# A change to a kernel

A Trainium2 kernel in raw Bass. Each change is traced through the code before it is run; then its result is given, and at the end why.

## The inputs

From the reference program:

~~~python
D_MODEL = 1024
BATCH = 1
SEQ = 256
DEPTH = 1
MIX_WIDTH = D_MODEL
DN_HEADS = 4
DN_HEAD_DIM = MIX_WIDTH // 2 // DN_HEADS
DN_WIDTH = DN_HEADS * DN_HEAD_DIM
CONV_WIDTH = 4
CHUNK = 64
POOL_WINDOWS = (2, 4, 8, 16)
POOL_GROUPS = len(POOL_WINDOWS)
POOL_WIDTH = MIX_WIDTH - DN_WIDTH
POOL_GROUP_DIM = POOL_WIDTH // POOL_GROUPS
IN_WIDTH = 4 * DN_WIDTH + 2 * DN_HEADS + POOL_WIDTH
PEER_HEADS = 8
N_KEYS = 128
N_EXPERTS = N_KEYS * N_KEYS
PEER_QUERY_DIM = 256
PEER_HALF = PEER_QUERY_DIM // 2
PEER_TOPK = 16
PEER_TOKEN_BLOCK = 128
EPS = 1e-6
PLE_DIM = 256
MOBA_HEADS = 8
MOBA_HEAD_DIM = D_MODEL // 16
MOBA_WIDTH = MOBA_HEADS * MOBA_HEAD_DIM
MOBA_BLOCK = 256
MOBA_TOPK = 3
MOBA_Q_CHUNK = 64
RET_HEADS = 4
RET_HEAD_DIM = D_MODEL // 8
RET_WIDTH = RET_HEADS * RET_HEAD_DIM
RET_CHUNK = 256
MIX_WIDTH_2 = MOBA_WIDTH + RET_WIDTH
IN_PROJ_WIDTH = 3 * MOBA_WIDTH + 4 * RET_WIDTH
SEQ_PAD_MULTIPLE = 256
D_FF = 2816
CONV_WIDTH_2 = 3
RMS_EPS = 1e-6
GN_EPS = 1e-5
def setup_inputs(seed=0):
    out = dict(first_inputs(seed))
    for name, value in second_inputs(seed + 1).items():
        if name != "x":
            out[name + "_2"] = value
    return out
def setup_inputs(seed=0):
    import zlib
    import numpy as np
    out = dict(_drawn_inputs(seed))
    spreads = {}
    factors = {'dn_norm_w': 3.133,
     'attn_norm_2': 3.216,
     'ret_norm_2': 7.194,
     'ffn_norm_2': 11.895,
     'conv_b_2': 31.267,
     'ple_norm_2': 200.0,
     'final_norm_2': 23.887,
     'p_2': 8.0,
     'w_ple_2': 8.0,
     'w_ple_gate_2': 8.0}
    for name, (base, spread) in spreads.items():
        noise = np.random.default_rng([zlib.crc32(name.encode()), seed]).standard_normal(out[name].shape)
        drawn = base * np.exp(spread * noise) if base else spread * noise
        out[name] = __import__('jax').numpy.asarray(drawn.astype(out[name].dtype))
    for name, factor in factors.items():
        out[name] = (out[name] * factor).astype(out[name].dtype)
    return out
~~~

## The kernel

This version passes the check below. Parts that the changes do not touch are left out, as marked.

~~~python
import concourse.bass as bass
from concourse import mybir
from contextlib import ExitStack
import numpy as np
F32 = mybir.dt.float32
F32R = mybir.dt.float32r
BF16 = mybir.dt.bfloat16
U32 = mybir.dt.uint32
ALU = mybir.AluOpType
ACT = mybir.ActivationFunctionType
AX = mybir.AxisListType
P = 128
T = 256
TB = T // P
D = 1024
KT = D // P
# ... lines 17 to 19 left out
PG = 4
NH = 8
TOPK = 16
NEG = -3.0e38
# ... lines 24 to 34 stand in the diff
N_PROJ1 = 20
W_OUT1 = W_PROJ1 + N_PROJ1
W_QUERY = W_OUT1 + KT
N_QUERY = 2 * NH
W_EXP = W_QUERY + N_QUERY
N_EXP = P
W_UP = W_EXP + N_EXP
# ... lines 42 to 52 left out
LEAD = 3
assert N_TILES % 4 == 0
CV = {}
_c = 0
for _n, _w in (("norm_mix", KT), ("conv", 48), ("dn_norm", 1), ("pool_scale", PG), ("norm_ffn", KT), ("norm_mid", KT),
               ("attn_norm", KT), ("ret_norm", RH), ("ffn_norm", KT), ("conv2", 3 * FF), ("conv2_b", FF),
               ("ple_norm", KT), ("final_norm", KT)):
# ... lines 60 to 72 stand in the diff
    ctx = ExitStack()
    with ctx:
        s = {n: ctx.enter_context(nc.semaphore("s_" + n)) for n in SEMS}
        top = [-(-nc.sbuf_base // 32) * 32]
        slab = ctx.enter_context(nc.sbuf_tensor("slab", [P, (nc.sbuf_bytes_remaining - 64) // 4], F32))
        def place(name, shape, dt=F32, at=None):
            size = int(np.prod(shape)) * (2 if dt == BF16 else 4)
            size = -(-size // 32) * 32
            if at is None:
                at, top[0] = top[0], top[0] + size
            else:
                at[0], at = at[0] + size, at[0]
            return nc.alloc_sbuf_tensor_at(name, [P] + list(shape), dt, offset=at)
# ... lines 86 to 90 left out
        ident = place("ident", [P])
# ... lines 92 to 94 left out
        small = top[0]
        x = place("x", [KT, T])
        pf = place("pf", [2, T])
        aux_end = top[0]
# ... lines 99 to 110 stand in the diff
        end = top[0]
        assert end <= nc.sbuf_usable_end, end
        a = [arena]
        h32 = place("h32", [KT, T], at=a)
        sq = place("sq", [KT, T], at=a)
# ... lines 116 to 144 left out
        X = place("X", I8, at=a)
# ... lines 146 to 158 left out
        gw_hi = place("gw_hi", [KT, 8], F32R, at=a)
        gw_lo = place("gw_lo", [KT, 8], F32R, at=a)
# ... lines 161 to 165 left out
        for n, w in (("ba", 16), ("beta", 8), ("nbeta", 8), ("t1", 8), ("t2", 8), ("e", 8), ("l", 8), ("ea", 4),
                     ("g", 8), ("gc", 8), ("egc", 4), ("bg", 4), ("kd", 4),
                     ("qk_ms", 16), ("qk_r", 16), ("o_ms", 8), ("o_r", 8)):
            col[n] = tok[:, c:c + w]
            c += w
        a = [common]
# ... lines 172 to 194 stand in the diff
        rgs = place("rgs", [RH, T], at=a)
        vv = place("vv", [TB, D], at=a)
        cs2 = place("cs2", [RH * 3 * P + 3 * P], at=a)
# ... lines 198 to 211 left out
        mix2 = place("mix2", [KT, T], at=a)
        fu = place("fu", [2, T], at=a)
        fg = place("fg", [2, T], at=a)
        gs = place("gs", [KT, T], at=a)
        pt = place("pt", [2, T], at=a)
# ... lines 217 to 227 stand in the diff
            return ap.unsqueeze(2).to_broadcast([P, ap.shape[1], n])
        def m3(ap, n):
            return ap.unsqueeze(1).to_broadcast([P, n, ap.shape[1]])
# ... lines 231 to 234 left out
        def _(sp):
# ... lines 236 to 240 left out
            with sp.Fori(1, N_TILES // 4) as i:
                for p in range(2):
                    sp.wait_ge(s["w_hi"], i * 4 + (2 * p - 2))
                    sp.wait_ge(s["w_lo"], i * 4 + (2 * p - 2))
                    sp.dma_start(raw[:, p, :], wts[bass.ds(i * 2 + p, 1), :, :].rearrange("a p n -> p (a n)"))\
                      .then_inc(rs[p], 16)
            for q in range(4):
                sp.wait_ge(s["norm_h"], 24 + q + 1)
# ... lines 249 to 251 left out
        def _(pl):
            pl.dma_start(ident[:, :], c1[:, 11 * P + PG * T:12 * P + PG * T]).then_inc(s["ident_in"], 16)
            pl.dma_start(gw[:, :, :], gate_w).then_inc(s["gate_w_in"], 16)
# ... lines 255 to 268 stand in the diff
        def split_hi(act, u, j, quad=None):
            if quad is None:
                if u >= N_TILES:
                    return
                act.wait_ge((s["raw0"], s["raw1"])[j // 2], 16 * (u // 4 + 1))
                if u >= RING:
                    act.wait_ge(s["w_used"], u - RING + 1)
            else:
                act.wait_ge((s["raw0"], s["raw1"])[j // 2], quad * 16 + 16)
                act.wait_ge(s["w_used"], quad * 4 + (j - RING + 1))
            nc.scalar.activation(whi[:, j, :], raw_tile(j // 2, j % 2), ACT.Copy).then_inc(s["w_hi"], 1)
        def split_lo(dve, u, j, quad=None):
            if quad is None:
                if u >= N_TILES:
                    return
                dve.wait_ge(s["w_hi"], u + 1)
                if u >= RING:
                    dve.wait_ge(s["w_used"], u - RING + 1)
            else:
                dve.wait_ge(s["w_hi"], quad * 4 + (j + 1))
                dve.wait_ge(s["w_used"], quad * 4 + (j - RING + 1))
            nc.vector.tensor_tensor(wlo[:, j, :], raw_tile(j // 2, j % 2), whi[:, j, :].bitcast(F32),
                                    ALU.subtract).then_inc(s["w_lo"], 1)
# ... lines 292 to 349 left out
                nc.vector.tensor_tensor(sq[:, 0, :], sq[:, 0, :], sq[:, 1, :], ALU.add).then_inc(s["sq_sum"], 1)
# ... lines 351 to 370 left out
        def norm_dve(dve, ch, i, first=1):
# ... lines 372 to 378 left out
                    nc.vector.tensor_copy(pair(x, q), accumulated(q)).then_inc(s["x_got"], 1)
# ... lines 380 to 421 left out
        def _(pe):
            tm = nc.tensor.matmul
# ... lines 424 to 542 left out
            for h in range(DH):
                o = bank(6, P, base=h * T + P)
                tm(o, S1[:, h, :], qd[:, h, :], start=True, stop=False)
                tm(o, Wv[:, DH + h, :], attnT[:, DH + h, :], start=False, stop=True).then_inc(s["o_ps"], 1)
# ... lines 547 to 560 left out
            for n in range(KT):
                pe.wait_ge(s["w_lo"], W_OUT1 + n + 1)
                if n >= 2:
                    pe.wait_ge(s["evac"], W_OUT1 + n - 1)
                gemm_tile(pe, n % RING, bank(n % 2, T), 1 if n == 0 else None)
            def seed(*banks):
                for b0 in banks:
                    m = tm(bank(4 + b0, 512), ident[:, :], x[:, 2 * b0:2 * b0 + 2, :],
                           start=True, stop=False, skip_group_check=True)
                return m
            seed(0, 1)
            square_sum(pe, 1)
# ... lines 573 to 579 stand in the diff
                           start=True, stop=True)
                m.then_inc(s["sc_ps"], 1)
            for j in range(4):
                pe.wait_ge(s["w_lo"], W_QUERY + j + 1)
                pe.wait_ge(s["evac"], W_QUERY + j - 1)
                gemm_tile(pe, j, bank(j % 2, T), 2 if j == 0 else None)
                if j >= 1:
                    pe.wait_ge(s["evac"], W_QUERY + j)
                    if j >= 3:
                        pe.wait_ge(s["scores"], j - 2)
                    scores(j - 1, kk[:, j - 1, :])
            with pe.Fori(1, N_QUERY // 4) as i:
                for j in range(4):
                    pe.wait_ge(s["w_lo"], i * 4 + (W_QUERY + j + 1))
                    pe.wait_ge(s["evac"], i * 4 + (W_QUERY + j - 1))
                    gemm_tile(pe, j, bank(j % 2, T))
                    pe.wait_ge(s["evac"], i * 4 + (W_QUERY + j))
                    pe.wait_ge(s["scores"], i * 4 + (j - 2))
                    scores((j - 1) % 4, kk[:, bass.ds(i * 4 + (j - 1), 1), :].rearrange("p a n -> p (a n)"))
            pe.wait_ge(s["evac"], W_EXP)
            pe.wait_ge(s["scores"], N_QUERY - 2)
            scores(3, kk[:, N_QUERY - 1, :])
            def hidden(j, r):
                gemm_tile(pe, j, bank(r, T))
            for n in range(4):
                pe.wait_ge(s["w_lo"], W_EXP + n + 1)
# ... lines 606 to 680 stand in the diff
                if k % 2 == 0:
                    pe.wait_ge(s["operand"], 4 * 3 + k // 2 + 1)
                j = u % 4
                for tb in range(TB):
                    for half in range(2):
                        m = products(bank(2 * tb + half, 512), ahi[:, k, tb * P:(tb + 1) * P],
                                     alo[:, k, tb * P:(tb + 1) * P], whi[:, j, half * 512:(half + 1) * 512],
                                     wlo[:, j, half * 512:(half + 1) * 512], k == 0, k == KT - 1)
                m.then_inc(s["w_used"], 1)
                if k == 3:
                    pe.wait_ge(s["x_got"], 4)
# ... lines 692 to 694 left out
            for n in range(N_QK2):
                pe.wait_ge(s["w_lo"], W_QK2 + n + 1)
# ... lines 697 to 705 left out
            def att_scores(h):
                r0, jt = MD * (h % 2), h // 2
                rows_ = slice(r0, r0 + MD)
                if h >= 2:
                    pe.wait_ge(s["s_max"], h - 1)
# ... lines 711 to 812 left out
        def _(act):
# ... lines 814 to 898 left out
            for j in range(4):
                hi_for(W_QUERY + j)
                act.wait_ge(s["w_used"], W_QUERY + j + 1)
                A(qs[:, j, :], bank(j % 2, T), ACT.Copy).then_inc(s["evac"], 1)
                if j:
                    act.wait_ge(s["sc_ps"], j)
                    A(sc[:, :, j - 1, :], bank(2 + (j - 1) % 2, T).rearrange("p (b n) -> p b n", b=TB), ACT.Copy)\
                        .then_inc(s["scores"], 1)
            with act.Fori(1, N_QUERY // 4) as i:
                for j in range(4):
                    split_hi(act, None, (j + LEAD) % 4, i + (W_QUERY // 4 + (1 if j + LEAD >= 4 else 0)))
                    act.wait_ge(s["w_used"], i * 4 + (W_QUERY + j + 1))
                    act.wait_ge(s["sc_ps"], i * 4 + (j - 3))
                    A(qs[:, j, :], bank(j % 2, T), ACT.Copy).then_inc(s["evac"], 1)
                    act.wait_ge(s["sc_ps"], i * 4 + j)
                    A(sc[:, :, bass.ds(i * 4 + (j - 1), 1), :].rearrange("p b a n -> p b (a n)"),
# ... lines 915 to 975 stand in the diff
                squares(act, 2, q)
            hi_for(W_V2)
# ... lines 978 to 989 left out
            act.wait_ge(s["w_used"], W_QK2)
            act.wait_ge(s["scale_ok"], 1)
# ... lines 992 to 997 left out
            def att_pt(h):
# ... lines 999 to 1001 left out
                A(pT[:, h % 2, :], bank(4 + h % 2, 3 * P), ACT.Copy).then_inc(s["pt_sb"], 1)
            def att_exp(h):
                act.wait_ge(s["s_max"], h + 1)
# ... lines 1005 to 1067 left out
        def _(dve):
# ... lines 1069 to 1076 left out
            def lo_for(u):
                split_lo(dve, u + LEAD, (u + LEAD) % 4)
# ... lines 1079 to 1081 left out
            V.tensor_tensor(gw_lo[:, :, :], gw[:, :, :], gw_hi[:, :, :].bitcast(F32), ALU.subtract).then_inc(s["gw_lo"], 1)
# ... lines 1083 to 1093 left out
                    V.tensor_copy(ba[0:8, :], bank(3, T, base=T)[0:8, :]).then_inc(s["ba_sb"], 1)
# ... lines 1095 to 1162 left out
            for l in range(1, 7):
# ... lines 1164 to 1181 left out
                if l == 5:
                    V.tensor_tensor(pa[:, :, PAD:], pa[:, :, PAD:], pp[:, :, PAD:], ALU.subtract).then_inc(s["pooled"], 1)
            dve.wait_ge(s["vn_ps"], 1)
            dve.wait_ge(s["w_sb"], 2)
            V.tensor_tensor(of(Wv, 1), of(Wv, 1), i4(4)[:, 0:DH, :], ALU.subtract).then_inc(s["vn_sb"], 1)
# ... lines 1187 to 1189 left out
            V.tensor_scalar(col["o_ms"], bank(2, NI), 1.0 / P, EPS, ALU.mult, ALU.add).then_inc(s["o_ms"], 1)
            dve.wait_ge(s["o_sqrt"], 1)
            V.reciprocal(col["o_r"], col["o_r"]).then_inc(s["o_rn"], 1)
# ... lines 1193 to 1201 left out
            for n in range(KT):
                u = W_OUT1 + n
                lo_for(u)
                dve.wait_ge(s["w_used"], u + 1)
                V.tensor_tensor(x[:, n, :], x[:, n, :], bank(n % 2, T), ALU.add).then_inc(s["evac"], 1)
# ... lines 1207 to 1367 stand in the diff
                for k in (2 * q, 2 * q + 1):
                    m = V.tensor_scalar(h32[:, k, :], bank(4, T, base=k * T), wm[:, k:k + 1], None, ALU.mult)
                m.then_inc(s["norm_h"], 1)
# ... lines 1371 to 1376 left out
            for q in range(4):
                V.tensor_copy(pair(x, q), accumulated(q)).then_inc(s["x_got"], 1)
            for u in range(W_V2 + 1, W_V2 + 4):
                lo_for(u)
            def norm_inverse(i):
                dve.wait_ge(s["ssq"], i + 1)
                V.tensor_scalar(rms[:, :], bank(6, TB), 1.0 / D, EPS, ALU.mult, ALU.add).then_inc(s["norm_ms"], 1)
                dve.wait_ge(s["norm_sqrt"], i + 1)
                V.reciprocal(rms[:, :], rstd[:, :]).then_inc(s["norm_r"], 1)
                dve.wait_ge(s["norm_r"], i + 1)
# ... lines 1387 to 1389 left out
            dve.wait_ge(s["norm_bc"], 3)
            dve.wait_ge(s["x_got"], 4)
            ch(V.tensor_copy(r_row[:, :], bank(7, T)))
            for q in range(4):
# ... lines 1394 to 1396 left out
                m.then_inc(s["norm_h"], 1)
# ... lines 1398 to 1404 left out
            V.tensor_tensor(r_row[:, :], r_row[:, :], bank(7, T), ALU.mult).then_inc(s["scale_ok"], 1)
# ... lines 1406 to 1432 left out
                V.tensor_scalar(mx[:, h, 2:4], mx[:, h, 0:2], -(MD ** -0.5), None, ALU.mult).then_inc(s["s_max"], 1)
# ... lines 1434 to 1463 left out
            V.tensor_tensor(ro[:, :, :], ro[:, :, :], b3(rst[:, 2, :], P), ALU.mult).then_inc(s["r_norm"], 1)
# ... lines 1465 to 1509 left out
            for n in range(KT):
# ... lines 1511 to 1513 left out
                V.tensor_tensor(x[:, n, :], x[:, n, :], gs[:, n, :], ALU.add).then_inc(s["ple_add"], 1)
# ... lines 1515 to 1534 left out
def constants():
    i = np.arange(P)
    low = np.float32(-1e30)
    blk = lambda l: ((i[:, None] >> (l + 1)) == (i[None, :] >> (l + 1))) & (((i[:, None] >> l) & 1) == 1) \
        & (((i[None, :] >> l) & 1) == 0)
    c1 = [i[:, None] <= i[None, :], np.where(i[:, None] > i[None, :], 0, low), blk(0)] + [blk(l).T for l in range(7)]
# ... lines 1541 to 1547 stand in the diff
        log_g = np.log(1.0 - 2.0 ** (-5.0 - r))
        d = np.where(q >= k, np.exp(log_g * np.maximum(q - k, 0)), 0.0) * P ** -0.5
        ret += [d[0:P, :], d[P:, P:]]
    dist = np.where(q <= k, (q - k).astype(np.float64), -1e30)
    c2 = np.concatenate(ret + [dist[0:P, 0:P], dist[P:, :]], axis=1).astype(np.float32)
    return c1, c2
def kernel(**a):
# ... lines 1555 to 1558 left out
    c1, c2 = constants()
# ... lines 1560 to 1598 left out
    got = run(nc, [{"in_" + n: v for n, v in arrays.items()}], core_ids=[0]).results[0]["out_0_dram"]
    return np.ascontiguousarray(got.transpose(1, 0, 2).reshape(D, T).T).reshape(1, T, D)
~~~

## The check

Each version is built for the chip and then run in the instruction-level simulator with its race detector on. The run must end, and the outputs must be finite and agree with the reference within bounds. A version can fail by a data race, a semaphore race, a deadlock, NaN or inf, wrong values, a read of memory that it has not written, or a refusal by the build. The simulator fills memory that was never written with NaN and refuses most reads of bytes that still belong to an earlier tile.

## Change 1, to the kernel above

~~~diff
--- before.py
+++ after.py
@@ -24,11 +24,8 @@
 EPS = 1e-6
 MH, MD = 8, 64
 RH = 4
-EVERY_A, EVERY_B = 8, 4
-CHOSEN_AT = 60
-CV_AT = 48
-GT = 4
-N_GROUPS = T // GT
+BEAT = 1.5
+EXP_AT = (0, 8, 20, 32, 44, 56, 68, 80)
 FF = 2816 // P
 PAD = 16
 W_PROJ1 = 0
@@ -60,13 +57,13 @@
     CV[_n] = _c
     _c += _w
 N_CV = _c
-SEMS = """ba_row ba_sb gw_hi gw_lo scale_ok sq_sum key_eq key_mul x_got r_norm rt_ps ident_in norm_r norm_bc qk_rn
+SEMS = """ba_row ba_sb gw_hi gw_lo scale_ok sq_sum x_got r_norm rt_ps ident_in norm_r norm_bc qk_rn
 qk_bc o_rn o_bc k_used tt_ok attn_ready x_in vec_in c1_in gate_w_in row_in wpool_in keys_in c2_in ple_in
 out_done dve_step ones_ready w_hi w_lo w_used raw0 raw1 x_sq ssq norm_ms norm_sqrt norm_h src_hi operand
 evac conv_done silu_done qk_sq qk_ss qk_ms qk_sqrt qk_norm ba gate_in gate_sig gate_e gate_l gate_ea
 g_ready gb gsub gexp kk qkt kvt kv_ready An_ready AnT AnT_sb amt U U_sb Tp w_ps w_sb kcd_ps kcd_sb s1_ps
 s1_sb vn_ps vn_sb o_ps o_sq o_ss o_ms o_sqrt mix_dn pooled pool_ps mix_pool sc_ps scores seeded cv_ready
-cv_exp cf_ready topk idxT idxT_sb gate_parts oh_eq oh1 g_ps g_mul gelu p_hi p_split s_ps s_max s_exp
+cv_exp zero_ok zeroed count_in pick scat gd0 gd1 g_mul gelu p_hi p_split s_ps s_max s_exp
 s_norm pt_ps pt_sb ao_ps ao_sb v_sb rs_ps rs_sb ro_ps rxc r_sq r_ms r_sqrt mix_ret evac2 rg_done ff_conv
 ff_gelu ff_mul ff_hi ff_split ple_gate ple_hi ple_op ple_add""".split()
 def program(nc, x_t, vecs, wts, c1, gate_w, rows, w_pool, keys, c2, ple_t, out):
@@ -99,12 +96,23 @@
         phi = place("phi", [2, T], F32R)
         plo = place("plo", [2, T], F32R)
         aux = [small]
-        kT = place("kT", [2, T], BF16, at=aux)
-        gT = place("gT", [3, T], BF16, at=aux)
-        iota = place("iota", [P, GT], BF16, at=aux)
-        oh2 = place("oh2", [2, P, GT], BF16, at=aux)
-        oheq = place("oheq", [2, N_EXP // 2, GT], BF16, at=aux)
-        oh1 = place("oh1", [2, 3, N_EXP // 2, GT], BF16, at=aux)
+        v16 = place("v16", [TB, 2, TOPK], at=aux)
+        i16 = place("i16", [TB, 2, TOPK], U32, at=aux)
+        i16f = place("i16f", [TB, 2, TOPK], at=aux)
+        cand = place("cand", [TB, TOPK * TOPK], at=aux)
+        cv = place("cv", [2, TB, TOPK], at=aux)
+        ci = place("ci", [TB, TOPK], U32, at=aux)
+        cj = place("cj", [2, TB, TOPK], U32, at=aux)
+        cf = place("cf", [2, TB, TOPK], at=aux)
+        eq = place("eq", [TB, TOPK, TOPK], at=aux)
+        key = place("key", [2, TB, TOPK], at=aux)
+        gsum = place("gsum", [3, TB], at=aux)
+        gate = place("gate", [TB, NH, TOPK], at=aux)
+        spot = place("spot", [TB, NH, TOPK], U32, at=aux)
+        count = place("count", [TOPK + TB], at=aux)
+        assert aux[0] <= small + 4 * KT * T
+        aux = [small]
+        gd = place("gd", [2, 4, T], at=aux)
         assert aux[0] <= aux_end
         arena = top[0]
         ea = place("ea", [N_EXP, T])
@@ -172,23 +180,9 @@
         qs = place("qs", [4, T], at=a)
         kk = place("kk", [2 * NH, P], at=a)
         assert a[0] <= arena + 4 * T * N_EXP // 2
-        a = [arena + 4 * T * N_EXP // 2]
-        b = list(a)
+        sc_at = N_EXP - 4 * NH // 2
+        a = [arena + 4 * T * sc_at]
         sc = place("sc", [TB, 2 * NH, P], at=a)
-        eq0 = place("eq0", [TB * NH, TOPK, TOPK], at=b)
-        eq1 = place("eq1", [TB * NH, TOPK, TOPK], at=b)
-        cand = place("cand", [TB * NH, TOPK * TOPK], at=a)
-        v16 = place("v16", [TB, 2 * NH, TOPK], at=a)
-        i16 = place("i16", [TB, 2 * NH, TOPK], U32, at=a)
-        i16f = place("i16f", [TB, 2 * NH, TOPK], at=a)
-        cv = place("cv", [TB * NH, TOPK], at=a)
-        ci = place("ci", [TB * NH, TOPK], U32, at=a)
-        cj = place("cj", [2, TB * NH * TOPK], U32, at=a)
-        cf = place("cf", [2, TB * NH * TOPK], at=a)
-        gates = place("gates", [3, TB, P], at=a)
-        gsum = place("gsum", [2, TB * NH], at=a)
-        iota16 = place("iota16", [P], at=a)
-        grest = place("grest", [T], at=a)
         assert a[0] <= end
         a = [common]
         qk2 = place("qk2", [16, T], at=a)
@@ -217,11 +211,11 @@
         pthi = place("pthi", [2, T], F32R, at=a)
         ptlo = place("ptlo", [2, T], F32R, at=a)
         assert a[0] <= end
+        dense = nc.dram_tensor("gates_dense", (N_EXP * P * T, 1), F32).ap()
         ps = ctx.enter_context(nc.psum_tensor("ps", [P, 8, 512], F32))
         flat = ps[:, :, :].rearrange("p b n -> p (b n)")
         def bank(b0, n, base=0):
             return flat[:, b0 * 512 + base:b0 * 512 + base + n]
-        i16s = i16f[:, :, :, :].rearrange("p b (h c) k -> p (b h) c k", c=2)
         def vcol(name, j=0):
             return vec[:, CV[name] + j:CV[name] + j + 1]
         def b3(ap, n):
@@ -255,14 +249,36 @@
             pl.dma_start(row[:, :], rows.partition_broadcast(P)).then_inc(s["row_in"], 16)
             pl.dma_start(cst[:, :], c1[:, 0:11 * P + PG * T]).then_inc(s["c1_in"], 16)
             pl.dma_start(wp[:, :, :], w_pool).then_inc(s["wpool_in"], 16)
+            blank = pf[:, :, :].rearrange("p a t -> p (a t)")
+            nc.gpsimd.memset(blank, 0.0).then_inc(s["zero_ok"], 1)
+            pl.wait_ge(s["zero_ok"], 1)
+            rows_ = dense.rearrange("(p a b) o -> p a (b o)", p=P, b=2 * T)
+            n_rows = rows_.shape[1] // 4
+            for part in range(4):
+                pl.wait_ge(s["evac"], 4 * part + 2)
+                pl.dma_start(rows_[:, part * n_rows:(part + 1) * n_rows, :], m3(blank, n_rows)).then_inc(s["zeroed"], 16)
             pl.wait_ge(s["operand"], 8)
             pl.dma_start(kk[:, :, :], keys).then_inc(s["keys_in"], 16)
-            pl.dma_start(iota16[:, :], c1[:, 12 * P + PG * T:13 * P + PG * T]).then_inc(s["keys_in"], 16)
-            for half_, e in ((0, eq0), (1, eq1)):
-                pl.wait_ge(s["key_eq"], half_ + 1)
-                nc.gpsimd.tensor_tensor(e[:, :, :, :], e[:, :, :, :],
-                                        i16s[:, :, half_, :].unsqueeze(2).to_broadcast([P, TB * NH, TOPK, TOPK]),
-                                        ALU.mult).then_inc(s["key_mul"], 1)
+            pl.wait_ge(s["seeded"], 1)
+            pl.wait_ge(s["norm_h"], 8)
+            pl.dma_start(count[:, :], c1[:, 12 * P + PG * T:12 * P + PG * T + TOPK + TB]).then_inc(s["count_in"], 16)
+            pl.wait_ge(s["zeroed"], 64)
+            for h in range(NH):
+                pl.wait_ge(s["pick"], h + 1)
+                if h:
+                    pl.wait_ge(s["scat"], 16 * TB * TOPK * h)
+                for tb in range(TB):
+                    for k in range(TOPK):
+                        pl.indirect_dma_start(
+                            out=dense, out_offset=bass.IndirectOffsetOnAxis(ap=spot[:, tb, h, k:k + 1], axis=0),
+                            in_=gate[:, tb, h, k:k + 1], in_offset=None, compute_op=ALU.add).then_inc(s["scat"], 16)
+            pl.wait_ge(s["scat"], 16 * TB * TOPK * NH)
+            by_tile = dense.rearrange("(n p t) o -> p n (t o)", p=P, t=T)
+            for quad in range(N_EXP // 4):
+                if quad >= 2:
+                    pl.wait_ge(s["g_mul"], 4 * (quad - 1))
+                pl.dma_start(gd[:, quad % 2, :, :], by_tile[:, 4 * quad:4 * quad + 4, :])\
+                  .then_inc((s["gd0"], s["gd1"])[quad % 2], 16)
             pl.wait_ge(s["p_split"], N_EXP)
             pl.dma_start(cs2[:, :], c2).then_inc(s["c2_in"], 16)
             pl.dma_start(pt[:, :, :], ple_t).then_inc(s["ple_in"], 16)
@@ -573,7 +589,7 @@
             seed(2)
             norm_row(pe, 1)
             seed(3).then_inc(s["seeded"], 1)
-            pe.wait_ge(s["keys_in"], 32)
+            pe.wait_ge(s["keys_in"], 16)
             def scores(slot, key):
                 for tb in range(TB):
                     m = tm(bank(2 + slot % 2, P, base=tb * P), qs[:, slot, tb * P:(tb + 1) * P], key,
@@ -606,75 +622,21 @@
                 if n >= 2:
                     pe.wait_ge(s["gelu"], n - 1)
                 hidden(n, n % 2)
-            with pe.Fori(1, CHOSEN_AT // 4) as i:
+            with pe.Fori(1, N_EXP // 4) as i:
                 for n in range(4):
                     pe.wait_ge(s["w_lo"], i * 4 + (W_EXP + n + 1))
                     pe.wait_ge(s["gelu"], i * 4 + (n - 1))
                     hidden(n, n % 2)
-            for n in range(4):
-                pe.wait_ge(s["w_lo"], W_EXP + CHOSEN_AT + n + 1)
-                pe.wait_ge(s["gelu"], CHOSEN_AT + n - 1)
-                hidden(n, n % 2)
-                if n == 0:
-                    pe.wait_ge(s["topk"], 1)
-                    pe.wait_ge(s["scores"], N_QUERY)
-                    for q in range(3):
-                        for tb in range(TB):
-                            m = nc.tensor.transpose(bank(2, P, base=q * T + tb * P), gates[:, q, tb, :], ident[:, :])
-                    m.then_inc(s["idxT"], 1)
-            half = N_EXP // 2
-            def gate_group(j):
-                for t in range(GT):
-                    for part in range(3):
-                        m = tm(bank(2 + j, half, base=t * half), oh2[:, j, :, t], oh1[:, j, part, :, t],
-                               start=part == 0, stop=part == 2)
-                m.then_inc(s["g_ps"], 1)
-            for n in range(4):
-                pe.wait_ge(s["w_lo"], W_EXP + half + n + 1)
-                pe.wait_ge(s["gelu"], half + n - 1)
-                hidden(n, n % 2)
-                if n == 1:
-                    pe.wait_ge(s["gate_parts"], 1)
-                for g in ((), (0, 1), (2,), (3, 4))[n]:
-                    pe.wait_ge(s["oh1"], g + 1)
-                    if g >= 2:
-                        pe.wait_ge(s["g_mul"], g - 1)
-                    gate_group(g % 2)
-            with pe.Fori(1, N_EXP // 8) as i:
-                for n in range(4):
-                    pe.wait_ge(s["w_lo"], i * 4 + (W_EXP + half + n + 1))
-                    pe.wait_ge(s["gelu"], i * 4 + (half + n - 1))
-                    hidden(n, n % 2)
-                    pe.wait_ge(s["oh1"], i * 4 + (n + 2))
-                    pe.wait_ge(s["g_mul"], i * 4 + n)
-                    gate_group((n + 1) % 2)
             def add_outer(j, xh, xl):
                 for k in range(KT):
                     m = products(bank(4, T, base=k * T), *w_k(j, k), xh, xl, False, False)
                 m.then_inc(s["w_used"], 1)
-            with pe.Fori(0, N_EXP // 8 - 1) as i:
+            with pe.Fori(0, N_EXP // 4) as i:
                 for n in range(4):
                     pe.wait_ge(s["w_lo"], i * 4 + (W_UP + n + 1))
                     pe.wait_ge(s["p_split"], i * 4 + (n + 1))
                     add_outer(n, phi[:, n % 2, :], plo[:, n % 2, :])
-                    pe.wait_ge(s["oh1"], i * 4 + (N_GROUPS + n + 2))
-                    pe.wait_ge(s["g_mul"], i * 4 + (N_GROUPS + n))
-                    gate_group((n + 1) % 2)
-            for n in range(half - 4, half):
-                pe.wait_ge(s["w_lo"], W_UP + n + 1)
-                pe.wait_ge(s["p_split"], n + 1)
-                add_outer(n % 4, phi[:, n % 2, :], plo[:, n % 2, :])
-                if n < half - 1:
-                    pe.wait_ge(s["oh1"], N_GROUPS + n + 2)
-                    pe.wait_ge(s["g_mul"], N_GROUPS + n)
-                    gate_group((n + 1) % 2)
-            with pe.Fori(0, N_EXP // 8) as i:
-                for n in range(4):
-                    pe.wait_ge(s["w_lo"], i * 4 + (W_UP + half + n + 1))
-                    pe.wait_ge(s["p_split"], i * 4 + (half + n + 1))
-                    add_outer(n, phi[:, n % 2, :], plo[:, n % 2, :])
             pe.wait_ge(s["gelu"], N_EXP)
-            pe.wait_ge(s["g_mul"], 2 * N_GROUPS)
             for k in range(KT):
                 u = W_V2 + k
                 pe.wait_ge(s["w_lo"], u + 1)
@@ -915,61 +877,49 @@
                       bank(2 + (j - 1) % 2, T).rearrange("p (b n) -> p b n", b=TB), ACT.Copy).then_inc(s["scores"], 1)
             act.wait_ge(s["sc_ps"], N_QUERY)
             A(sc[:, :, N_QUERY - 1, :], bank(3, T).rearrange("p (b n) -> p b n", b=TB), ACT.Copy).then_inc(s["scores"], 1)
-            half = N_EXP // 2
             row_of = lambda e: ea[:, e, :] if isinstance(e, int) else \
                 ea[:, bass.ds(e, 1), :].rearrange("p a t -> p (a t)")
-            def gelu(n, quad=None, base=0):
-                u = W_EXP + base + n + LEAD
+            def gelu(n, quad=None):
+                u = W_EXP + n + LEAD
                 if quad is None:
                     split_hi(act, u, u % 4)
-                    act.wait_ge(s["w_used"], W_EXP + base + n + 1)
-                    A(row_of(base + n), bank(n % 2, T), ACT.Gelu).then_inc(s["gelu"], 1)
+                    act.wait_ge(s["w_used"], W_EXP + n + 1)
+                    A(row_of(n), bank(n % 2, T), ACT.Gelu).then_inc(s["gelu"], 1)
                 else:
                     split_hi(act, None, u % 4, quad + u // 4)
-                    act.wait_ge(s["w_used"], quad * 4 + (W_EXP + base + n + 1))
-                    A(row_of(quad * 4 + (base + n)), bank(n % 2, T), ACT.Gelu).then_inc(s["gelu"], 1)
-            with act.Fori(0, CV_AT // 4) as i:
-                for n in range(4):
-                    gelu(n, i)
-            act.wait_ge(s["cv_ready"], 1)
-            A(cv[:, :, :], cv[:, :, :], ACT.Exp).then_inc(s["cv_exp"], 1)
-            with act.Fori(CV_AT // 4, CHOSEN_AT // 4) as i:
-                for n in range(4):
-                    gelu(n, i)
-            gelu(0, None, CHOSEN_AT)
+                    act.wait_ge(s["w_used"], quad * 4 + (W_EXP + n + 1))
+                    A(row_of(quad * 4 + n), bank(n % 2, T), ACT.Gelu).then_inc(s["gelu"], 1)
+            def p_hi(n, quad=None):
+                if quad is None:
+                    act.wait_ge(s["g_mul"], n + 1)
+                    if n >= 2:
+                        act.wait_ge(s["w_used"], W_UP + n - 1)
+                    A(phi[:, n % 2, :], row_of(n), ACT.Copy).then_inc(s["p_hi"], 1)
+                else:
+                    act.wait_ge(s["g_mul"], quad * 4 + (n + 1))
+                    act.wait_ge(s["w_used"], quad * 4 + (W_UP + n - 1))
+                    A(phi[:, n % 2, :], row_of(quad * 4 + n), ACT.Copy).then_inc(s["p_hi"], 1)
             act.wait_ge(s["seeded"], 1)
-            act.wait_ge(s["idxT"], 1)
-            A(kT[:, :, :], bank(2, 2 * T).rearrange("p (q t) -> p q t", q=2), ACT.Copy)
-            A(gT[:, 0, :], bank(3, T), ACT.Copy).then_inc(s["idxT_sb"], 1)
+            for h in range(NH):
+                act.wait_ge(s["cv_ready"], h + 1)
+                A(cv[:, h % 2, :, :], cv[:, h % 2, :, :], ACT.Exp).then_inc(s["cv_exp"], 1)
+                until = EXP_AT[h + 1] if h + 1 < NH else N_EXP - 4
+                if until > EXP_AT[h]:
+                    with act.Fori(EXP_AT[h] // 4, until // 4) as i:
+                        for n in range(4):
+                            gelu(n, i)
+            for n in range(N_EXP - 4, N_EXP):
+                gelu(n)
+                if n == N_EXP - 3:
+                    p_hi(0)
+            split_hi(act, W_UP + LEAD, (W_UP + LEAD) % 4)
             for n in range(1, 4):
-                gelu(n, None, CHOSEN_AT)
-            act.wait_ge(s["gate_parts"], 1)
-            for n in range(4):
-                gelu(n, None, half)
-            with act.Fori(1, N_EXP // 8) as i:
-                for n in range(4):
-                    gelu(n, i, half)
-            def p_hi(n, quad=None, base=0):
-                u = W_UP + base + n + LEAD
-                if quad is None:
-                    if base + n >= 2:
-                        act.wait_ge(s["w_used"], W_UP + base + n - 1)
-                    A(phi[:, n % 2, :], row_of(base + n), ACT.Copy).then_inc(s["p_hi"], 1)
-                    split_hi(act, u, u % 4)
-                else:
-                    act.wait_ge(s["w_used"], quad * 4 + (W_UP + base + n - 1))
-                    A(phi[:, n % 2, :], row_of(quad * 4 + (base + n)), ACT.Copy).then_inc(s["p_hi"], 1)
-                    split_hi(act, None, u % 4, quad + u // 4)
-            act.wait_ge(s["g_mul"], N_GROUPS)
-            for n in range(4):
                 p_hi(n)
-            with act.Fori(1, N_EXP // 8) as i:
+                split_hi(act, W_UP + n + LEAD, (W_UP + n + LEAD) % 4)
+            with act.Fori(1, N_EXP // 4) as i:
                 for n in range(4):
                     p_hi(n, i)
-            act.wait_ge(s["g_mul"], 2 * N_GROUPS)
-            with act.Fori(0, N_EXP // 8) as i:
-                for n in range(4):
-                    p_hi(n, i, half)
+                    split_hi(act, None, (W_UP + n + LEAD) % 4, i + (W_UP + n + LEAD) // 4)
             act.wait_ge(s["p_split"], N_EXP)
             for q in range(4):
                 operand_act(act, 3, h32, q)
@@ -1207,161 +1157,133 @@
                 if n in (4, 6):
                     square_add(dve, ch, 1, n // 2 - 1)
             norm_dve(dve, ch, 1, 3)
-            for u in range(W_QUERY, W_EXP):
-                lo_for(u)
-            half = N_EXP // 2
-            at = [0]
+            at = [W_QUERY]
+            spent = [0.0]
             def next_tile(n=1):
                 for _ in range(n):
-                    if at[0] < half:
-                        lo_for(W_EXP + at[0])
-                        at[0] += 1
-            dve.wait_ge(s["scores"], N_QUERY)
-            sets = [(tb, m) for tb in range(TB) for m in range(2 * NH)]
-            def top16(vals, idx, data, keys_, every):
-                def each(one):
-                    for n, k in enumerate(keys_):
-                        m = one(k)
-                        if n % every == every - 1:
-                            ch(m)
-                            next_tile()
-                    ch(m) if len(keys_) % every else None
-                each(lambda k: V.max(out=vals(k)[:, 0:8], in_=data(k)))
-                each(lambda k: V.max_index(out=idx(k)[:, 0:8], in_max=vals(k)[:, 0:8], in_values=data(k)))
+                    lo_for(at[0])
+                    at[0] += 1
+            def spend(us):
+                spent[0] += us
+                if spent[0] >= BEAT:
+                    spent[0] -= BEAT
+                    next_tile()
+            next_tile(LEAD)
+            def top16(vals, idx, data, sets, us):
+                def each(one, extra):
+                    for k in sets[:-1]:
+                        one(k)
+                        spend(us + extra)
+                    ch(one(sets[-1]))
+                    spend(us + extra)
+                each(lambda k: V.max(out=vals(k)[:, 0:8], in_=data(k)), 0.0)
+                each(lambda k: V.max_index(out=idx(k)[:, 0:8], in_max=vals(k)[:, 0:8], in_values=data(k)), 0.08)
                 each(lambda k: V.match_replace(out=data(k), in_to_replace=vals(k)[:, 0:8], in_values=data(k),
-                                               imm_value=NEG))
-                each(lambda k: V.max(out=vals(k)[:, 8:16], in_=data(k)))
-                each(lambda k: V.max_index(out=idx(k)[:, 8:16], in_max=vals(k)[:, 8:16], in_values=data(k)))
-            top16(lambda k: v16[:, k[0], k[1], :], lambda k: i16[:, k[0], k[1], :], lambda k: sc[:, k[0], k[1], :],
-                  sets, EVERY_A)
-            V.tensor_copy(i16f[:, :, :, :], i16[:, :, :, :])
-            v16s = v16[:, :, :, :].rearrange("p b (h c) k -> p (b h) c k", c=2)
-            for k in range(TB * NH):
-                m = V.tensor_tensor(cand[:, k, :].rearrange("p (a b) -> p a b", b=TOPK),
-                                    b3(v16s[:, k, 0, :], TOPK), m3(v16s[:, k, 1, :], TOPK), ALU.add)
-                if k % EVERY_B == EVERY_B - 1:
-                    next_tile()
-            ch(m)
-            top16(lambda k: cv[:, k, :], lambda k: ci[:, k, :], lambda k: cand[:, k, :], range(TB * NH), EVERY_B)
-            ch(V.tensor_copy(gsum[:, 0, :], cv[:, :, 0]))
-            V.tensor_tensor(cv[:, :, :], cv[:, :, :], b3(gsum[:, 0, :], TOPK), ALU.subtract).then_inc(s["cv_ready"], 1)
-            civ = ci[:, :, :].rearrange("p g k -> p (g k)")
-            V.tensor_scalar(cj[:, 0, :], civ, 4, None, ALU.logical_shift_right)
-            ch(V.tensor_scalar(cj[:, 1, :], civ, 15, None, ALU.bitwise_and))
-            V.tensor_copy(cf[:, :, :], cj[:, :, :]).then_inc(s["cf_ready"], 1)
-            dve.wait_ge(s["keys_in"], 32)
-            dve.wait_ge(s["cf_ready"], 1)
-            eqf = lambda e: e[:, :, :, :].rearrange("p g k j -> p (g k) j")
-            next_tile()
-            nh = TB * NH * TOPK // 2
-            for half_, e in ((0, eq0), (1, eq1)):
+                                               imm_value=NEG), 0.08)
+                each(lambda k: V.max(out=vals(k)[:, 8:16], in_=data(k)), 0.0)
+                each(lambda k: V.max_index(out=idx(k)[:, 8:16], in_max=vals(k)[:, 8:16], in_values=data(k)), 0.08)
+            over_k = lambda ap: ap.unsqueeze(3).to_broadcast([P, TB, TOPK, TOPK])
+            over_j = lambda ap: ap.unsqueeze(2).to_broadcast([P, TB, TOPK, TOPK])
+            eq3 = eq[:, :, :, :].rearrange("p b k j -> p (b k) j")
+            cand4 = cand[:, :, :].rearrange("p b (k j) -> p b k j", k=TOPK)
+            def candidates(h):
+                dve.wait_ge(s["scores"], 2 * h + 2)
+                top16(lambda k: v16[:, k[0], k[1], :], lambda k: i16[:, k[0], k[1], :],
+                      lambda k: sc[:, k[0], 2 * h + k[1], :], [(tb, c) for tb in range(TB) for c in range(2)], 0.28)
+                ch(V.tensor_tensor(cand4, over_k(v16[:, :, 0, :]), over_j(v16[:, :, 1, :]), ALU.add))
+                spend(0.7)
+            def choose(h):
+                best = cv[:, h % 2, :, :]
+                top16(lambda tb: best[:, tb, :], lambda tb: ci[:, tb, :], lambda tb: cand[:, tb, :], [0, 1], 0.42)
+                ch(V.tensor_copy(gsum[:, 0, :], best[:, :, 0]))
+                V.tensor_tensor(best, best, b3(gsum[:, 0, :], TOPK), ALU.subtract).then_inc(s["cv_ready"], 1)
+                assert at[0] + LEAD - 1 - W_EXP <= EXP_AT[h] + LEAD - 1, (h, at[0])
+                spend(0.3)
+            def locate(h):
+                V.tensor_copy(i16f[:, :, :, :], i16[:, :, :, :])
+                V.tensor_scalar(cj[:, 0, :, :], ci[:, :, :], 4, None, ALU.logical_shift_right)
+                ch(V.tensor_scalar(cj[:, 1, :, :], ci[:, :, :], 15, None, ALU.bitwise_and))
+                ch(V.tensor_copy(cf[:, :, :, :], cj[:, :, :, :]))
+                spend(0.5)
+                if h == 0:
+                    dve.wait_ge(s["count_in"], 16)
                 for c in range(2):
-                    m = V.tensor_tensor(eqf(e)[:, c * nh:(c + 1) * nh, :], b3(cf[:, half_, c * nh:(c + 1) * nh], TOPK),
-                                        m3(iota16[:, 0:TOPK], nh), ALU.is_equal)
-                    if c == 0:
-                        next_tile()
-                m.then_inc(s["key_eq"], 1)
-                next_tile()
-            dve.wait_ge(s["cv_exp"], 1)
-            ch(V.tensor_reduce(out=gsum[:, 0, :], in_=cv[:, :, :], op=ALU.add, axis=AX.X))
-            ch(V.reciprocal(gsum[:, 1, :], gsum[:, 0, :]))
-            V.tensor_tensor(gates[:, 2, :, :].rearrange("p b (g k) -> p (b g) k", k=TOPK), cv[:, :, :],
-                            b3(gsum[:, 1, :], TOPK), ALU.mult)
-            for half_, e in ((0, eq0), (1, eq1)):
-                next_tile(2)
-                dve.wait_ge(s["key_mul"], half_ + 1)
-                m = V.tensor_reduce(out=gates[:, half_, :, :].rearrange("p b n -> p (b n)"), in_=eqf(e), op=ALU.add,
-                                    axis=AX.X)
-            m.then_inc(s["topk"], 1)
-            assert at[0] < CHOSEN_AT
-            next_tile(CHOSEN_AT + 1 - at[0])
-            def one_hots(t, j, h):
-                v = [a_[:, q, bass.ds(t, GT)] if not isinstance(t, int) else a_[:, q, t:t + GT]
-                     for a_, q in ((kT, 0), (kT, 1))]
-                V.tensor_tensor(oh2[:, j, :, :], iota[:, :, :], m3(v[1], P), ALU.is_equal)
-                V.tensor_tensor(oheq[:, j, :, :], iota[:, h * half:(h + 1) * half, :], m3(v[0], half),
-                                ALU.is_equal).then_inc(s["oh_eq"], 1)
-            def first_keys_gated(g, t, j):
-                dve.wait_ge(s["oh_eq"], g + 1)
-                v = gT[:, :, t:t + GT] if isinstance(t, int) else gT[:, :, bass.ds(t, GT)]
-                V.tensor_tensor(oh1[:, j, :, :, :], oheq[:, j, :, :].unsqueeze(1).to_broadcast([P, 3, half, GT]),
-                                v.unsqueeze(2).to_broadcast([P, 3, half, GT]), ALU.mult).then_inc(s["oh1"], 1)
-            def apply_gates(g, t, j, h):
-                dve.wait_ge(s["g_ps"], g + 1)
-                v = ea[:, h * half:(h + 1) * half, :].rearrange("p e t -> p t e")
-                v = v[:, t:t + GT, :] if isinstance(t, int) else v[:, bass.ds(t, GT), :]
-                V.tensor_tensor(v, v, bank(2 + j, GT * half).rearrange("p (t e) -> p t e", t=GT), ALU.mult)\
-                 .then_inc(s["g_mul"], 1)
-            def lay_out(n, quad, h):
-                g = n + h * N_GROUPS
-                t = n * GT
-                if quad is not None:
-                    g, t = quad * 4 + g, quad * (4 * GT) + t
-                if quad is not None or g >= 2:
-                    dve.wait_ge(s["g_ps"], g - 1)
-                one_hots(t, n % 2, h)
-                first_keys_gated(g, t, n % 2)
-            def apply(n, quad, h):
-                g = n + h * N_GROUPS
-                t = n * GT
-                if quad is not None:
-                    g, t = quad * 4 + g, quad * (4 * GT) + t
-                apply_gates(g, t, n % 2, h)
-            dve.wait_ge(s["idxT_sb"], 1)
-            ch(V.tensor_tensor(grest[:, :], bank(3, T), gT[:, 0, :], ALU.subtract))
-            ch(V.tensor_copy(gT[:, 1, :], grest[:, :]))
-            ch(V.tensor_tensor(gT[:, 2, :], grest[:, :], gT[:, 1, :], ALU.subtract))
-            V.tensor_copy(iota[:, :, :], b3(iota16[:, :], GT)).then_inc(s["gate_parts"], 1)
-            dve.wait_ge(s["gate_parts"], 1)
-            next_tile()
-            lay_out(0, None, 0)
-            next_tile(half)
-            assert at[0] == half
-            lay_out(1, None, 0)
-            def hidden_step(n, quad=None):
-                u = W_EXP + half + n + LEAD
-                split_lo(dve, None, u % 4, quad + u // 4) if quad is not None else lo_for(u - LEAD)
-                lay_out(n + 2, quad, 0) if n < half - 2 else lay_out(n + 2 - half, None, 1)
-                apply(n, quad, 0)
-            dve.wait_ge(s["gelu"], half)
-            for n in range(4):
-                hidden_step(n)
-            with dve.Fori(1, N_EXP // 8 - 1) as i:
-                for n in range(4):
-                    hidden_step(n, i)
-            for n in range(half - 4, half):
-                hidden_step(n)
-            def p_lo(e, r):
-                dve.wait_ge(s["p_hi"], e + 1)
-                src = ea[:, e, :] if isinstance(e, int) else ea[:, bass.ds(e, 1), :].rearrange("p a t -> p (a t)")
-                V.tensor_tensor(plo[:, r, :], src, phi[:, r, :].bitcast(F32), ALU.subtract).then_inc(s["p_split"], 1)
-            def output_step(n, quad=None, h=0):
-                e = n + 1 + h * half
-                u = W_UP + h * half + n + LEAD
-                if quad is not None or n < half - 1:
-                    p_lo(e if quad is None else quad * 4 + e, (n + 1) % 2)
-                split_lo(dve, None, u % 4, quad + u // 4) if quad is not None else lo_for(u - LEAD)
-                if h == 0:
-                    if quad is not None or n < half - 2:
-                        lay_out(n + 2, quad, 1)
-                    apply(n, quad, 1)
-            p_lo(0, 0)
+                    ch(V.tensor_tensor(eq3, b3(cf[:, c, :, :].rearrange("p b k -> p (b k)"), TOPK),
+                                       m3(count[:, 0:TOPK], TB * TOPK), ALU.is_equal))
+                    spend(0.7)
+                    ch(V.tensor_tensor(eq[:, :, :, :], eq[:, :, :, :], over_j(i16f[:, :, c, :]), ALU.mult))
+                    spend(0.7)
+                    ch(V.tensor_reduce(out=key[:, c, :, :].rearrange("p b k -> p (b k)"), in_=eq3, op=ALU.add, axis=AX.X))
+                    spend(0.7)
+                ch(V.scalar_tensor_tensor(key[:, 0, :, :], key[:, 0, :, :], float(P), key[:, 1, :, :], ALU.mult, ALU.add))
+                V.scalar_tensor_tensor(spot[:, :, h, :], key[:, 0, :, :], float(T), b3(count[:, TOPK:], TOPK),
+                                       ALU.mult, ALU.add)
+                spend(0.3)
+            def weigh(h):
+                assert at[0] + LEAD - 1 - W_EXP >= EXP_AT[h], (h, at[0])
+                dve.wait_ge(s["cv_exp"], h + 1)
+                soft = cv[:, h % 2, :, :]
+                ch(V.tensor_reduce(out=gsum[:, 1, :], in_=soft, op=ALU.add, axis=AX.X))
+                ch(V.reciprocal(gsum[:, 2, :], gsum[:, 1, :]))
+                V.tensor_tensor(gate[:, :, h, :], soft, b3(gsum[:, 2, :], TOPK), ALU.mult).then_inc(s["pick"], 1)
+                spend(0.5)
+            dve.wait_ge(s["seeded"], 1)
+            for h in range(NH):
+                candidates(h)
+                if h:
+                    weigh(h - 1)
+                choose(h)
+                locate(h)
+            next_tile(3)
+            weigh(NH - 1)
+            next_tile((W_EXP - at[0]) % 4)
+            assert at[0] % 4 == 0 and at[0] + 4 < W_UP, at[0]
+            with dve.Fori(at[0] // 4, W_UP // 4 - 1) as i:
+                for j in range(4):
+                    split_lo(dve, None, (j + LEAD) % 4, i + (j + LEAD) // 4)
+            row_of = lambda e: ea[:, e, :] if isinstance(e, int) else \
+                ea[:, bass.ds(e, 1), :].rearrange("p a t -> p (a t)")
+            def apply(n, oct_=None):
+                got = (s["gd0"], s["gd1"])[n // 4 % 2]
+                if oct_ is None:
+                    dve.wait_ge(got, n // 8 * 16 + 16)
+                    e = n
+                else:
+                    dve.wait_ge(got, oct_ * 16 + (n // 8 * 16 + 16))
+                    e = oct_ * 8 + n
+                V.tensor_tensor(row_of(e), row_of(e), gd[:, n // 4 % 2, n % 4, :], ALU.mult).then_inc(s["g_mul"], 1)
+            def p_lo(n, oct_=None):
+                if oct_ is None:
+                    dve.wait_ge(s["p_hi"], n + 1)
+                    e = n
+                else:
+                    dve.wait_ge(s["p_hi"], oct_ * 8 + (n + 1))
+                    e = oct_ * 8 + n
+                V.tensor_tensor(plo[:, n % 2, :], row_of(e), phi[:, n % 2, :].bitcast(F32), ALU.subtract)\
+                 .then_inc(s["p_split"], 1)
+            lo_for(W_UP - 4)
+            dve.wait_ge(s["gelu"], 2)
+            apply(0)
+            lo_for(W_UP - 3)
+            apply(1)
+            dve.wait_ge(s["g_mul"], 1)
+            p_lo(0)
+            lo_for(W_UP - 2)
+            lo_for(W_UP - 1)
             dve.wait_ge(s["gelu"], N_EXP)
-            for n in range(4):
+            def output_step(n, oct_=None):
+                u = W_UP + n + LEAD
+                if oct_ is not None or n + 2 < N_EXP:
+                    apply(n + 2, oct_)
+                if oct_ is not None or n + 1 < N_EXP:
+                    p_lo(n + 1, oct_)
+                split_lo(dve, None, u % 4, oct_ * 2 + u // 4) if oct_ is not None else lo_for(u - LEAD)
+            with dve.Fori(0, N_EXP // 8 - 1) as i:
+                for n in range(8):
+                    output_step(n, i)
+            for n in range(N_EXP - 8, N_EXP):
                 output_step(n)
-            with dve.Fori(1, N_EXP // 8 - 1) as i:
-                for n in range(4):
-                    output_step(n, i)
-            for n in range(half - 4, half):
-                output_step(n)
-            p_lo(half, 0)
-            with dve.Fori(0, N_EXP // 8 - 1) as i:
-                for n in range(4):
-                    output_step(n, i, 1)
-            for n in range(half - 4, half):
-                output_step(n, None, 1)
             dve.wait_ge(s["w_used"], W_V2)
-            dve.wait_ge(s["g_mul"], 2 * N_GROUPS)
             ch(V.tensor_tensor(wm[:, :], vec[:, CV["norm_mid"]:CV["norm_mid"] + KT],
                                vec[:, CV["attn_norm"]:CV["attn_norm"] + KT], ALU.mult))
             for q in range(4):
@@ -1541,7 +1463,7 @@
     t = np.arange(T)
     inv = [np.broadcast_to(np.float32(1) / np.minimum(t + 1, 2 << g).astype(np.float32), (P, T)) for g in range(PG)]
     c1 = np.concatenate([np.asarray(m, np.float32) for m in c1 + inv + [np.where(i[:, None] <= i[None, :], 0, low),
-                                                                np.eye(P), np.broadcast_to(i, (P, P))]], axis=1)
+                                                                np.eye(P), np.broadcast_to(i[0:TOPK], (P, TOPK)), i[:, None], i[:, None] + P]], axis=1)
     q, k = np.arange(T)[None, :], np.arange(T)[:, None]
     ret = []
     for r in range(RH):
~~~

### Trace

1. Hunks in order.
 - Constants: `EVERY_A` through `N_GROUPS` go; `BEAT` and `EXP_AT` arrive.
 - `SEMS`: the key_eq, topk, idxT, oh1 and g_ps families leave; `zero_ok zeroed count_in pick scat gd0 gd1` arrive.
 - `aux`: per-head top-k buffers over `x`, with `gd` over the same bytes.
 - Arena: `sc` moves to row 112 of `ea`; the batched top-k buffers go.
 - DRAM scratch `dense`.
 - Pool: zero fill, scatter-add, reload.
 - PE: gate matmuls and transposes go; `keys_in` drops to 16.
 - ACT: per-head Exp between gelus; `p_hi` waits on `g_mul`.
 - DVE: top-k per head, then gate, split and output loops.
 - `c1`: the P×P iota becomes 18 columns.

2. Space in `aux`, whose limit is `small + 4 * KT * T`, or 8192 bytes. v16, i16 and i16f take 768. cand 2048 gives 2816. cv 256 gives 3072, ci 128 gives 3200, cj 3456, cf 3712. eq 2048 gives 5760, key 6016, gsum (24 padded to 32) 6048. gate 1024 gives 7072, spot 8096, count (72 padded to 96) 8192. The assert uses `<=`, so it holds exactly. `gd` is 2·4·256·4 = 8192, below `aux_end`. `sc` is 16384 bytes, or 16 rows of `ea`: rows 112 to 127.

3. These buffers lie on `x`. Can `x` still be read? DVE waits `seeded`, which `seed(3).then_inc` raises after the PE's last read of `x` before the top-k, and DVE's own norm reads are covered by its `src_hi` waits, since ACT raises `src_hi` only after waiting `norm_h`. Pool's `count` load waits both `seeded` and `norm_h` 8. `x` is next written by the `x_got` copies, after every `apply`.

4. Zero fill: 128·128·256 = 4194304 elements; per partition 32768 = 64 rows of 512, in four parts of 16. The source `blank` is memset and awaited through `zero_ok`. The `evac` waits are 2, 6, 10 and 14, inside the 20 projection tiles. `wait_ge(s["zeroed"], 64)` covers four DMAs by their full total, so increments arriving out of order do not matter. Other uses of `pf` are in omitted lines, so an early use cannot be ruled out from print.

5. Do the scatters race on `dense`? `spot` = (key0·128 + key1)·256 + t, with t from the count columns i and i+128. The greatest value is 4194303, below 2^24, so fp32 holds it exactly. Within one DMA the 128 partitions have 128 tokens, so indices are unique. Over k, the sixteen chosen pairs differ; over tb, tokens differ. So the 32 DMAs of a head touch distinct elements. Two heads may pick the same expert for one token; `wait_ge(s["scat"], 16 * TB * TOPK * h)` waits for all 512·h first. The Trainium skill's DMA page warns that an accumulate loses against another access of the same bytes unless the earlier semaphore is awaited; that wait is present where addresses can repeat. Issue from GpSimd suits accumulation. A detector that took each indirect DMA as the whole tensor would object; the printed lines do not show that.

6. Are `spot` and `gate` ready? `locate(h)` writes spot, then `weigh(h)` has two `ch` steps and raises `pick` on the gate product. Pool waits `pick` h+1. The final `scat` wait of 4096 precedes the first `gd` load, so overwriting spot, gate and cv is ordered after every reader; Exp was awaited through `cv_exp`.

7. `gd` ring: quads 0 and 1 load freely; quad 2 waits `g_mul` 4, quad 3 waits 8. Each semaphore has one DMA in flight. `apply(8)` uses n//4%2 = 0 and waits 32 on gd0, which is quad 2. In the loop at oct 14, n = 7, apply takes tile 14·8+9 = 121; the tail begins at 122. `by_tile` is p = second key, n = first key, matching `spot` and the removed one-hot layout.

8. Selection. `cand4[b,k,j]` = v0[k]+v1[j], so the index splits as >>4 and &15. `eq` compares cf with 0..15, multiplies by i16f over j and reduces over j. Operands have three free dimensions, like the removed `oh1` product. RAW steps have `ch`; the copy to i16f, without its own, is followed by three `ch` steps before use.

9. Does the lo pacing meet the asserts? W_QUERY = 28, W_EXP = 44, W_UP = 172. Candidates spend 7.26, choose 4.68 before its assert and 0.3 after, locate 5.0, weigh 0.5.
 - choose(0): 11.94 makes 7 tiles, at = 31+7 = 38; −6 ≤ 0.
 - weigh(0): 24.5 makes 16, at = 47; 5 ≥ 0.
 - choose(1): 29.68, at = 50; 6 ≤ 8.
 - choose(3): 65.16, at = 74; 30 ≤ 32. weigh(3): 77.72, at = 82; 40 ≥ 32.
 - choose(7): 136.12, at = 121; 77 ≤ 80.
 - After locate(7): 125, plus 3 is 128; weigh(7): 86 ≥ 80.
 
 128 is a multiple of 4, and 132 < 172. The loop 32..41 splits tiles 131 to 170, and `lo_for(W_UP - 4)` does 171. No gap.

10. Can ACT and DVE block each other? Before Exp h, ACT has split tiles through W_EXP+EXP_AT[h]+2, which the choose assert keeps at or above DVE's need. Before `weigh`, DVE has supplied the lo tiles that gelus below EXP_AT[h] need. At the end, gelu(125) splits 172, then `p_hi(0)` waits `g_mul` 1; DVE's `apply(0)` needs only tile 171's hi, gelu 2 and gd0. Then p_lo(0), 173, 174. Output step 0 needs hi 175, split after w_used 172. Step 1's p_lo(2) needs w_used 173, supplied by p_split 1. Progress continues.

11. Does a gelu overwrite `sc` early? Row 112 comes after Exp 7, which waits `cv_ready` 8, raised after DVE's last `sc` read. `phi` reuse waits `w_used` W_UP+n−1; `plo` inherits this through `p_hi`. `p_lo` follows its `apply` through `p_hi`'s `g_mul` wait, and tile 0 has an explicit one.

12. Removed PE waits served removed products and their readers, or stand again in the merged loops. `keys_in` 16 matches the one remaining DMA.

13. No fault was followed to a failure. The riskiest new access is the overlapping scatter-adds to `dense`, closed by distinct indices within a head and `wait_ge(s["scat"], 16 * TB * TOPK * h)` between heads. Remaining doubts are a conservative DRAM race report and the omitted uses of `pf`. The forecast is a pass.

Verdict before the run: it passes the check (chance of passing: 75 in 100).

### Result

The version passed the check. It also gave the right result on a Trainium2 chip.

## Why change 1 passed

A near version failed with a data race:

~~~text
RaceCondition: Single-core race (core 0)
READ(x_58) without proper synchronization with prior op WRITE(count_75) that updates s_count_in to 16, but this READ only waited on s_count_in >= 0. The prior op is SDMA packets on SWDGE queue 0 (qPoolDynamic) engines 0,1,2,3,4,5,6,7,8,9,10,11,12,13,14,15 (#10 on engine 0).
Prior Instruction I-204 :  PL DMACopy wait:S[s_seeded]>=1 out=[dt.float32@count_75_set:[[18, 128], [1, 18]]] in=[dt.float32@in_c1_set+2560:[[2578, 128], [1, 18]]] queue=qPoolDynamic mode=Copy oob_is_err=True cce_op=AluOpType.bypass single_packet=False ant_dge_precooked=False  update:S[s_count_in]+=16
[cut]
~~~

From that version to this one:

~~~diff
--- before.py
+++ after.py
@@ -26,5 +26,5 @@
 RH = 4
 BEAT = 1.5
-EXP_AT = (0, 4, 16, 28, 40, 52, 64, 76)
+EXP_AT = (0, 8, 20, 32, 44, 56, 68, 80)
 FF = 2816 // P
 PAD = 16
@@ -261,4 +261,5 @@
             pl.dma_start(kk[:, :, :], keys).then_inc(s["keys_in"], 16)
             pl.wait_ge(s["seeded"], 1)
+            pl.wait_ge(s["norm_h"], 8)
             pl.dma_start(count[:, :], c1[:, 12 * P + PG * T:12 * P + PG * T + TOPK + TB]).then_inc(s["count_in"], 16)
             pl.wait_ge(s["zeroed"], 64)
@@ -1197,5 +1198,5 @@
                 ch(V.tensor_copy(gsum[:, 0, :], best[:, :, 0]))
                 V.tensor_tensor(best, best, b3(gsum[:, 0, :], TOPK), ALU.subtract).then_inc(s["cv_ready"], 1)
-                print('choose',h,at[0]-W_EXP)
+                assert at[0] + LEAD - 1 - W_EXP <= EXP_AT[h] + LEAD - 1, (h, at[0])
                 spend(0.3)
             def locate(h):
@@ -1220,5 +1221,5 @@
                 spend(0.3)
             def weigh(h):
-                print('weigh',h,at[0]-W_EXP)
+                assert at[0] + LEAD - 1 - W_EXP >= EXP_AT[h], (h, at[0])
                 dve.wait_ge(s["cv_exp"], h + 1)
                 soft = cv[:, h % 2, :, :]
~~~

The easiest break is the new `count` load. In `aux`, `count` occupies bytes 8096 to 8192 from `small`. `x` starts there too, each of its eight tiles takes 1024 bytes, so the load lands in the tail of `x[:, 7, :]`. `seeded` reports the PE's reads of `x` up to `seed(3)` and what the PE had waited for by then. The norm's last multiplies on the DVE also read `x`, and nothing in `seeded` orders those against a Pool-queue DMA.

The near version lacked `pl.wait_ge(s["norm_h"], 8)`. Its message shows the load, I-204, carrying only `wait:S[s_seeded]>=1` while a READ(x_58) conflicts with WRITE(count_75). The reader is not named; it is likely the DVE's last multiply of the second norm. `norm_h` rises once per quarter (the later wait is `24 + q + 1`), so 8 is the last quarter of norm 1, which covers tile 7. In the printed mid norm the increment sits on the last multiply of each quarter (`m.then_inc(s["norm_h"], 1)`); norm 1's own lines are left out, so it is an inference that there too the increment sits on the instruction that reads `x` and the wait covers its completion.

The deciding rule generalises the message: an overwrite must be ordered after every reader, on each engine. The top-k writes of the DVE come after `seeded` and after the DVE's own `src_hi` waits, and ACT raises `src_hi` only after waiting `norm_h`, so they are ordered after the DVE's reads too. Before the change this hazard was absent: `iota16` was loaded into the arena, not over `x`.

The trace in hindsight. The forecast was right. Step 3 decided it: it named both `seeded` and `norm_h` 8 as guards of the `count` load over `x`, and step 2's total places `count` at the very end of `x`. The recounted pacing (38, 47, 50, 74, 82, 121, 125, 128), the 8192 bytes and 4194303 agree with the code. Step 13 ranked the scatter-adds above this load as the riskiest access, although the near run broke at the load. The pass settles the doubts about a conservative race report on `dense` and about omitted uses of `pf`. Step 3 rested on left-out norm lines.

To carry over. When a DMA target is newly placed over a live buffer, list every engine that still reads those bytes and check that the DMA's queue waits for each one, directly or through a chain of waits; a semaphore from one reader does not cover another whose completion that reader had not waited for.
